# A change to a kernel

A Trainium2 kernel in raw Bass. Each change is traced through the code before it is run; then its result is given, and at the end why.

## The inputs

From the reference program:

~~~python
D_MODEL = 2048
BATCH = 1
SEQ = 256
DEPTH = 1
DEC_BATCH = 8
DEC_SEQ = 16
PAST_LEN = 256
CHUNK = 64
N_META = 16
H_ATT = 4
DQK_ATT = 128
DV_ATT = 256
H_M = 4
DQK_M = 128
DV_M = 256
D_FF = 4 * D_MODEL
N_BUCKETS = 32
MAX_DISTANCE = 128
Q_BLOCK = 128
M_BLOCK = 64
EPS = 1e-6
NEG = -1e30
ATT_QK = H_ATT * 2 * DQK_ATT
ATT_V = H_ATT * DV_ATT
M_QK = H_M * DQK_M
M_V = H_M * DV_M
N_IN = 2 * ATT_QK + ATT_V + 2 * M_QK + M_V + 2 * H_M + M_V
kernel_name = 'hymba_diffattn_mlstm_stream_step'
_drawn_inputs = setup_inputs
def setup_inputs(seed: int = 0) -> dict:
    key = jax.random.key(seed)
    ks = jax.random.split(key, 32)
    f32 = jnp.float32
    def nrm(k, shape, s):
        return s * jax.random.normal(k, shape, f32)
    return {
        'x_prompt': nrm(ks[0], (BATCH, SEQ, D_MODEL), 1.0),
        'x_sample': nrm(ks[1], (DEC_BATCH, DEC_SEQ, D_MODEL), 1.0),
        'cache_k': nrm(ks[2], (DEPTH, DEC_BATCH, PAST_LEN, H_ATT, 2 * DQK_ATT), 1.0),
        'cache_v': nrm(ks[3], (DEPTH, DEC_BATCH, PAST_LEN, H_ATT, DV_ATT), 1.0),
        'state_C': nrm(ks[4], (DEPTH, DEC_BATCH, H_M, DV_M, DQK_M), 1.0),
        'state_n': nrm(ks[5], (DEPTH, DEC_BATCH, H_M, DQK_M), 1.0),
        'state_m': nrm(ks[6], (DEPTH, DEC_BATCH, H_M), 1.0),
        'meta_tokens': nrm(ks[7], (N_META, D_MODEL), 1.0),
        'rel_bias': nrm(ks[8], (N_BUCKETS, H_ATT), 0.5),
        'norm1_g': 1.0 + nrm(ks[9], (DEPTH, D_MODEL), 0.02),
        'w_in': nrm(ks[10], (DEPTH, D_MODEL, N_IN), D_MODEL ** -0.5),
        'b_i': nrm(ks[11], (DEPTH, H_M), 0.1),
        'b_f': 3.0 + nrm(ks[12], (DEPTH, H_M), 0.1),
        'q_norm_g': 1.0 + nrm(ks[13], (DEPTH, DQK_ATT), 0.02),
        'k_norm_g': 1.0 + nrm(ks[14], (DEPTH, DQK_ATT), 0.02),
        'lambda_q1': nrm(ks[15], (DEPTH, DQK_ATT), 0.1),
        'lambda_k1': nrm(ks[16], (DEPTH, DQK_ATT), 0.1),
        'lambda_q2': nrm(ks[17], (DEPTH, DQK_ATT), 0.1),
        'lambda_k2': nrm(ks[18], (DEPTH, DQK_ATT), 0.1),
        'subln_g': 1.0 + nrm(ks[19], (DEPTH, DV_ATT), 0.02),
        'mnorm_g': 1.0 + nrm(ks[20], (DEPTH, M_V), 0.02),
        'w_out': nrm(ks[21], (DEPTH, D_MODEL, D_MODEL), D_MODEL ** -0.5),
        'norm2_g': 1.0 + nrm(ks[22], (DEPTH, D_MODEL), 0.02),
        'w_up': nrm(ks[23], (DEPTH, D_MODEL, D_FF), D_MODEL ** -0.5),
        'w_down': nrm(ks[24], (DEPTH, D_FF, D_MODEL), D_FF ** -0.5),
    }
def setup_inputs(seed=0):
    import zlib
    import numpy as np
    out = dict(_drawn_inputs(seed))
    spreads = {}
    factors = {'q_norm_g': 4.987, 'k_norm_g': 2.852, 'subln_g': 5.732, 'mnorm_g': 8.0, 'norm2_g': 3.436}
    for name, (base, spread) in spreads.items():
        noise = np.random.default_rng([zlib.crc32(name.encode()), seed]).standard_normal(out[name].shape)
        drawn = base * np.exp(spread * noise) if base else spread * noise
        out[name] = __import__('jax').numpy.asarray(drawn.astype(out[name].dtype))
    for name, factor in factors.items():
        out[name] = (out[name] * factor).astype(out[name].dtype)
    return out
~~~

## The kernel

This version passes the check below. Parts that the changes do not touch are left out, as marked.

~~~python
import math
from contextlib import ExitStack
import concourse.bass as bass
from concourse import mybir
P = 128
D = 2048
KT = D // P
SEQ, BD, TD, PAST, META = 256, 8, 16, 256, 16
CHUNK = 64
NH, DQ, DV = 4, 128, 256
DFF = 4 * D
NS = BD * TD
NPR = META + SEQ
TOK = NS + NPR
ROWS = (NS, P, P, NPR - 2 * P)
STARTS = (NPR, 0, P, 2 * P)
SAMPLE = slice(NPR, TOK)
LIVE = slice(META, TOK)
TAIL = ROWS[3]
KEYS = PAST + TD
ATTW = NH * 2 * DQ
N_MQ = 2 * ATTW + NH * DV
N_GATE = N_MQ + 2 * NH * DQ + NH * DV
# ... lines 24 to 31 left out
QKEYS = (P + META, NPR)
# ... lines 33 to 49 left out
X_HALF = (P - META) // 2
# ... lines 51 to 59 left out
STEPS = [x for n in range(BD) for x in (n, ("p", n // 2, n % 2))]
# ... lines 61 to 73 left out
HEAD_AT = (("rows", 0), ("decay", 0), ("scores", 1), ("expo", 1), ("ksw", 1), ("states", 2), ("weigh", 3), ("cn", 4),
           ("take0", 4), ("take1", 5), ("take2", 5), ("take3", 6), ("num", 6), ("hsum", 6), ("cp", 7), ("og", 7),
           ("hroot", 8), ("hturn", 11), ("gate", 11))
EXPO_LATE, EXPO_TAIL = 3 * P, 5 * P
DVX = DV + 2
# ... lines 79 to 91 left out
    last = 4 * (T_HEADS - T_M) - 1
# ... lines 93 to 101 left out
    last = 4 * (T_OUT - T_HEADS - 1)
# ... lines 103 to 112 left out
Y_STARTS = (NPR, META, META + P)
Y_OUT = 2 * len(Y_PLAN)
Y_OUT_SUMMED = 2 * 2 * 4
LAST_IN_BANK = [("nout")] + [(x, *y, NH - 1) for x, y in (("num", (0,)), ("num", (1,)), ("num", (2,)), ("cp", ()),
# ... lines 117 to 128 left out
def plan_banks():
# ... lines 130 to 166 left out
    for _, what, h in HEAD_PLAN:
# ... lines 168 to 177 left out
        elif what == "num":
            for x in range(3):
                u.add(("num", x, h), (4, 0, 1)[x])
# ... lines 181 to 191 left out
def build(nc, x_prompt, x_sample, cache_k, cache_v, state_C, state_n, state_m, meta_tokens, rel_bias, norm1_g,
# ... lines 193 to 198 left out
    with ctx:
# ... lines 200 to 217 left out
        with ExitStack() as s:
            gz = sb("gz", [P, 4 * NH * DV], scope=s)
        with ExitStack() as s:
            av_rows = sb("av_rows", [P, 4, NH * DV], scope=s)
        C_rows = sb("C_rows", [P, BD, 2, P])
        C_T = sb("C_T", [P, BD, DVX])
# ... lines 224 to 229 left out
        o_rows = sb("o_rows", [P, 2, DV])
# ... lines 231 to 241 left out
        m0 = sb("m0", [NH, BD])
        m_out = sb("m_out", [NH, BD + 1])
        cols = sb("cols", [P, 2, 4, NH])
# ... lines 245 to 264 left out
        with ExitStack() as s:
            kc = sb("kc", [P, 2, ATTW], scope=s)
            vc = sb("vc", [P, 2, 2, NH * DV], scope=s)
# ... lines 268 to 277 left out
        with ExitStack() as s:
# ... lines 279 to 282 left out
            k_rows = sb("k_rows", [P, 4, P], scope=s)
            v_rows = sb("v_rows", [P, 4, DVX], scope=s)
            h_rows = sb("h_rows", [P, 3, DV], scope=s)
            k_sw = sb("k_sw", [P, BD, P], scope=s)
            expo = sb("expo", [P, 6 * P], scope=s)
            q_iw = sb("q_iw", [P, BD // 2, 2, 2 * TD], scope=s)
            swm = sb("swm", [P, NH, BD], scope=s)
            k_swp = sb("k_swp", [P, 3, P], scope=s)
            C_pout = sb("C_pout", [P, 2, P], scope=s)
            n_in = sb("n_in", [BD * NH, P], scope=s)
            nT = sb("nT", [P, BD, NH], scope=s)
# ... lines 294 to 296 left out
            bmask = sb("bmask", [P, BD], scope=s)
# ... lines 298 to 309 left out
        def S(name):
            if name not in names:
                names[name] = sem(name)
            return names[name]
# ... lines 314 to 318 left out
        def filled(ins, key):
            ins.then_inc(full[uses[key][0]], 1)
# ... lines 321 to 350 left out
        def split_hi(e, pair, j, after=None):
# ... lines 352 to 362 left out
        def split_lo(e, pair, j, after=None):
# ... lines 364 to 370 left out
        def mm_tile(e, pair, j, hi, lo, before=None, after=None, at=slice(0, TOK), used=None, each=None):
# ... lines 372 to 394 left out
        def mm_out(e, t, after=None):
# ... lines 396 to 442 left out
        def mm_down(e, g, c2, half, tail=False):
# ... lines 444 to 456 left out
            for kq in range(4):
                pair, j = g * KT + 4 * c2 + (T_MLP // 2 + KT // 2 + 2 * half + kq // 2), kq % 2
                for qs in ((0,), (1,), (2, 3)) if tail and kq == 3 else ((0,), (1,), (2,), (3,)):
# ... lines 460 to 470 left out
        def _(e):
# ... lines 472 to 479 left out
            dma(xn[0:META, 1, later], meta_tokens[:, later], "x_small")
            e.wait_ge(S("tail_zero"), 2)
            dma(xn[0:TAIL, 3, later], x_prompt[0, 2 * P - META:SEQ, later], "x_small")
# ... lines 483 to 511 left out
            for h in range(NH):
# ... lines 513 to 515 left out
                for i in range(2):
                    dma(bias_p[:, h, i * QKEYS[0]:i * QKEYS[0] + QKEYS[i]],
                        bass.AP(tensor=bias_rows.tensor, offset=at - META - P * i,
# ... lines 519 to 526 left out
            with nc.allow_non_contiguous_dma("small"):
                dma(m_sample[0].rearrange("b h -> h b"), m_out[:, 0:BD], "m_stored")
                dma(m_prompt[0].rearrange("o h -> h o"), m_out[:, BD:BD + 1], "m_stored")
# ... lines 530 to 533 left out
            dma(vp[2 * P:NPR], av_rows[0:TAIL, 3], "v_stored")
            for b in range(1, BD):
# ... lines 536 to 578 left out
            dma(n_sample[0].rearrange("b h d -> (b h) d"), n_out[0:BD * NH], "n_stored")
            dma(n_prompt[0, 0], n_out[BD * NH:], "n_stored")
# ... lines 581 to 600 left out
        def _(e):
            xs, xp = x_sample.rearrange("b t d -> (b t) d"), x_prompt[0]
            for c in range(4):
                cs, there = slice(4 * c * P, 4 * (c + 1) * P), S(f"x_in{c}")
                if c == 0:
                    e.dma_start(xn[0:META, 1, cs], meta_tokens[:, cs]).then_inc(there, 16)
                e.dma_start(xn[:, 0, cs], xs[:, cs]).then_inc(there, 16)
                if c == 0:
                    e.dma_start(xn[META:META + X_HALF, 1, cs], xp[0:X_HALF, cs]).then_inc(there, 16)
# ... lines 610 to 651 left out
        def _(e):
            e.preload_act_table_set("natural_log_exp_and_others")
            e.dma_start(g1_rows[:], norm1_g[0].rearrange("(k p) -> k p", p=P)).then_inc(S("g1_in"), 16)
            for c in range(4):
                cs = slice(4 * c * P, 4 * (c + 1) * P)
                e.dma_start(xn[:, 2, cs], x_prompt[0, P - META:2 * P - META, cs]).then_inc(S(f"x_in{c}"), 16)
                at = 0 if c else X_HALF
                e.dma_start(xn[META + at:P, 1, cs], x_prompt[0, at:P - META, cs]).then_inc(S(f"x_in{c}"), 16)
                if c == 0:
                    e.wait_ge(S("tail_zero"), 1)
                    e.dma_start(xn[0:TAIL, 3, cs], x_prompt[0, 2 * P - META:SEQ, cs]).then_inc(S("x_in0"), 16)
# ... lines 663 to 670 left out
            def square_rows(r):
                e.activation(gz[0:ROWS[r], 0:D], xn[0:ROWS[r], r], ACT.Square,
                             accum_out=st4[0:ROWS[r], 0, r:r + 1]).then_inc(S("x_squared"), 1)
# ... lines 674 to 706 left out
            def qk_norm(t, q):
                u = t - T_AV
                cols = pair_cols(u)
                if q == 0:
                    if u:
                        done(e, ("n", u - 1, 1))
                    e.activation(n_sq[:, :, cols], zt[:, 2 * u:2 * u + 2, cols], ACT.Square).then_inc(S("n_squared"), 1)
                elif q == 2:
                    read_out(e, ("n", u, 0), ("n", u, 1))
                    e.activation(n_root[:, :, cols], n_mean[:, :, cols], ACT.Ln).then_inc(S("n_logged"), 1)
# ... lines 717 to 719 left out
                    e.activation(n_y[:, :, cols], n_root[:, :, cols], ACT.Exp, scale=-0.5).then_inc(S("n_rooted"), 1)
                    e.wait_ge(S("n_rooted"), u + 1)
                    e.activation(n_root[:, :, cols], n_y[:, :, cols], ACT.Square).then_inc(S("n_y2"), 1)
            for t in range(T_AV, T_M):
                split_hi(e, (t + 1) // 2, (t + 1) % 2, after=lambda q: qk_norm(t, q))
            def att_work():
                for slot, what, n in ATT_PLAN:
                    yield slot
                    step = STEPS[n] if what in ("exp", "turn", *OUT_STEPS) else None
                    if what == "ko":
# ... lines 730 to 735 left out
                        taken(e.activation(ko[0:TAIL, 3], b[0:TAIL, 3 * P:4 * P], ACT.Copy), ("ko", n))
# ... lines 737 to 742 left out
                        e.dma_start(kp[2 * P:NPR, cs], ko[0:TAIL, 3]).then_inc(S("ko_out"), 16)
                    elif what == "keys":
                        i = 2 * n[1]
                        k = take(e, ("kT", n[0], i))
                        if n[0]:
                            done(e, ("s", n[0] - 1, 1))
                        taken(e.activation(kT[:, 2 * i:2 * i + 2].rearrange("p c k -> p (c k)"), k[:], ACT.Copy),
                              ("kT", n[0], i))
                    elif what == "exp":
                        nk = keys_of(step)
                        e.wait_ge(S("neg_max"), n + 1)
                        for c in range(2):
                            last = e.activation(s_sb[:, c, 0:nk], s_sb[:, c, 0:nk], ACT.Exp, bias=smx[:, 1, c:c + 1],
                                                accum_out=smx[:, 2, c:c + 1])
                        last.then_inc(S("p_made"), 1)
                    elif what == "turn":
                        w = take(e, ("w", step))
                        if n >= 2:
                            done(e, ("o", STEPS[n - 2]))
                        parts = w_parts(step)
                        wide = [x for x in parts if x[1] == P]
                        ins = e.activation(wT[:, n % 2, 0:len(wide)].rearrange("p a q -> p (a q)"),
                                           w[:, 0:len(wide) * P], ACT.Copy)
                        if len(wide) < len(parts):
                            x = len(wide)
                            ins = e.activation(wT[0:TAIL, n % 2, x], w[0:TAIL, x * P:(x + 1) * P], ACT.Copy)
                        taken(ins, ("w", step))
                    elif what == "osum":
                        o = take(e, ("o", step))
                        if n >= 2:
                            done(e, ("oT", STEPS[n - 2]))
                        e.activation(o_rows[:, n % 2], o[:, 0:DV], ACT.Square,
                                     accum_out=ocol[:, n % 2, 0:1]).then_inc(S("o_squared"), 1)
                    elif what == "oroot":
                        c = ocol[:, n % 2]
                        e.wait_ge(S("o_meaned"), n + 1)
                        e.activation(c[:, 2:3], c[:, 1:2], ACT.Ln).then_inc(S("o_logged"), 1)
                        e.wait_ge(S("o_logged"), n + 1)
                        e.activation(c[:, 3:4], c[:, 2:3], ACT.Exp, scale=-0.5).then_inc(S("o_rooted"), 1)
                        e.wait_ge(S("o_scaled"), n + 1)
                        o = take(e, ("o", step))
                        taken(e.activation(o_rows[:, n % 2], o[:, 0:DV], ACT.Copy, scale=c[:, 5:6]), ("o", step))
                    elif what == "oturn":
                        b = take(e, ("oT", step))
                        for half in range(2):
                            bh = b[:, half * P:(half + 1) * P]
                            if is_stream(step):
                                at = NPR + step * TD
                                ins = e.activation(zt[:, half:8:2, at:at + TD],
                                                   bh.rearrange("p (h q) -> p h q", q=32)[:, :, 0:TD], ACT.Copy,
                                                   scale=g_sub[:, half:half + 1])
                            else:
                                _, h, i = step
                                at = META + i * P
                                ins = e.activation(zt[:, 2 * h + half, at:at + P], bh, ACT.Copy,
                                                   scale=g_sub[:, half:half + 1])
                        taken(ins, ("oT", step))
            side = Side(att_work())
            for t in range(T_M, T_HEADS):
                split_hi(e, (t + 1) // 2, (t + 1) % 2, after=lambda q: side())
            side.finish()
            def head_work():
                for slot, what, h in HEAD_PLAN:
# ... lines 806 to 811 stand in the diff
                                done(e, ("cp", h - 1))
                            e.activation(v_rows[:, 0:3, half * P:half * P + P],
                                         b[:, 0:3 * P].rearrange("p (r n) -> p r n", n=P), ACT.Copy)
                            ins = e.activation(v_rows[0:TAIL, 3, half * P:half * P + P], b[0:TAIL, 3 * P:4 * P],
                                               ACT.Copy)
                            taken(ins, (f"vn{half}", h))
                    elif what == "expo":
                        e.wait_ge(S("expo_pre"), h + 1)
                        for lo, hi_, r, n in ((0, P, 0, P), (P, EXPO_LATE, 1, P),
                                              (EXPO_LATE + P - META, EXPO_TAIL, 2, P),
                                              (EXPO_TAIL + P - TAIL, EXPO_TAIL + P, 3, TAIL)):
                            last = e.activation(expo[0:n, lo:hi_], expo[0:n, lo:hi_], ACT.Exp,
                                                bias=cols[0:n, 0, r, h:h + 1])
                        last.then_inc(S("expo_exp"), 1)
                    elif what == "states":
                        for i in range(4):
                            b = take(e, ("ct", h, i))
                            ins = e.activation(C_T[:, 2 * i:2 * i + 2, 0:DV], b[:].rearrange("p (s d) -> p s d", d=DV),
                                               ACT.Copy)
                            taken(ins, ("ct", h, i))
                    elif what == "hsum":
                        if h:
                            done(e, ("hT", 1, h - 1))
                            e.wait_ge(S("h_scaled"), h)
                        e.wait_ge(S("h_step"), 9 * h + 2)
                        for x in range(3):
                            b = take(e, ("num", x, h))
                            last = e.activation(h_rows[:, x], b[:, 0:DV], ACT.Square, accum_out=hc[:, 0, x:x + 1])
                        last.then_inc(S("h_squared"), 1)
                    elif what == "og":
                        if h:
                            e.wait_ge(S("og_log"), h)
                        e.wait_ge(S(f"mo_in{h % 2}"), 16 * (h // 2 + 1))
                        e.activation(og_abs[:], vo[:, 2:4], ACT.Abs).then_inc(S("og_step"), 1)
                        e.wait_ge(S("og_step"), 3 * h + 1)
                        e.activation(og_abs[:], og_abs[:], ACT.Exp, scale=-1.0).then_inc(S("og_step"), 1)
                        e.wait_ge(S("og_step"), 3 * h + 2)
                        e.activation(og_abs[:], og_abs[:], ACT.Ln, bias=1.0).then_inc(S("og_step"), 1)
                    elif what == "hroot":
                        e.wait_ge(S("h_meaned"), h + 1)
                        e.activation(hc[:, 5], hc[:, 4], ACT.Ln).then_inc(S("h_logged"), 1)
                        e.wait_ge(S("h_logged"), h + 1)
                        e.activation(hc[:, 6], hc[:, 5], ACT.Exp, scale=-0.5).then_inc(S("h_rooted"), 1)
                        e.wait_ge(S("og_log"), h + 1)
                        e.activation(vo[:, 2:4], vo[:, 2:4], ACT.Exp).then_inc(S("og_made"), 1)
                        e.wait_ge(S("h_scaled"), h + 1)
                        for x in range(3):
                            b = take(e, ("num", x, h))
                            taken(e.activation(h_rows[:, x], b[:, 0:DV], ACT.Copy, scale=hc[:, 8, x:x + 1]),
                                  ("num", x, h))
                    elif what == "mix":
                        read_out(e, ("hT", 0, h), ("hT", 1, h))
                        e.wait_ge(w_used, 4 * (T_OUT - 1) + 3 + h // 2)
                        for x in range(2):
                            e.activation(a_hi[:, 8 + 2 * h + x, LIVE], m1[:, h + 4 * x, LIVE],
                                         ACT.Copy).then_inc(S("mix_hi_made"), 1)
                    elif what == "att_mix":
                        e.wait_ge(w_used, 4 * (T_OUT - 1) + h + 1)
                        read_out(e, *[("oT", a) for a in STEPS])
                        for k in range(4 * h, 4 * h + 4):
# ... lines 872 to 929 left out
        def _(e):
# ... lines 931 to 934 left out
            e.memset(zt[:, 0:8, 0:META], 0.0).then_inc(S("z_set"), 1)
# ... lines 936 to 984 left out
            spans = [(NPR + n * TD, TD) for n in range(BD)] + [(0, NPR)]
            per = lambda x: x[0:NH, SAMPLE].rearrange("h (b t) -> h b t", t=TD)
            def gate(n):
# ... lines 988 to 1007 left out
                elif n == 8:
                    for s_, (at, w) in enumerate(spans):
                        last = e.tensor_tensor_scan(mrow[0:NH, at:at + w], lf[0:NH, at:at + w], ipre[0:NH, at:at + w],
                                                    m0[:, s_:s_ + 1] if s_ < BD else 0.0, ALU.add, ALU.max)
# ... lines 1012 to 1015 left out
                elif n == 11:
                    step(tt(per(swrow), per(arow), per(crow)[:, :, TD - 1:TD].to_broadcast([NH, BD, TD]), ALU.add))
                    step(ts(swrow[0:NH, 0:NPR], arow[0:NH, 0:NPR], crow[0:NH, NPR - 1:NPR], None, ALU.add))
                elif n == 12:
                    tt(iwrow[0:NH, 0:NS].rearrange("h (b t) -> h b t", t=TD), per(crow),
                       m0[:].rearrange("h (b o) -> h b o", o=1).to_broadcast([NH, BD, TD]),
                       ALU.add).then_inc(S("rows_ready"), 1)
                    e.tensor_copy(m_out[:, 0:BD], per(mrow)[:, :, TD - 1]).then_inc(S("m_out_made"), 1)
                    e.tensor_copy(m_out[:, BD:BD + 1], mrow[0:NH, NPR - 1:NPR]).then_inc(S("m_out_made"), 1)
                elif n == 17:
                    b = take(e, "gcols")
                    cols16 = cols[:].rearrange("p a r h -> p (a r) h")
# ... lines 1028 to 1031 left out
                    e.tensor_copy(cols16[0:TAIL, 3], psum16[0:TAIL, 3])
                    taken(e.tensor_copy(cols16[0:TAIL, 7], psum16[0:TAIL, 7]), "gcols")
# ... lines 1034 to 1063 left out
            def qk_norm(t, q):
                u = t - T_AV
                cols = pair_cols(u)
                if q == 0 and u >= 2:
                    take_av(u - 2)
                elif q == 1:
                    for x in range(2):
                        b = take(e, ("n", u, x))
                        ins = ts(n_mean[:, x, cols], b[:, cols], 1.0 / DQ, EPS, ALU.mult, ALU.add)
                        taken(ins, ("n", u, x))
                elif q == 3:
                    e.wait_ge(S("n_y2"), u + 1)
                    stt(n_root[:, :, cols], n_root[:, :, cols], -0.5, n_mean[:, :, cols], ALU.mult,
                        ALU.mult).then_inc(S("n_nwt"), 1)
                    e.wait_ge(S("n_nwt"), 2 * u + 1)
                    stt(n_y[:, :, cols], n_root[:, :, cols], 1.5, n_y[:, :, cols], ALU.add, ALU.mult).then_inc(S("n_nwt"), 1)
                    e.wait_ge(S("n_nwt"), 2 * u + 2)
                    pair = zt[:, 2 * u:2 * u + 2, cols]
                    stt(pair, pair, (g_q if u < 4 else g_k)[:, 0:1], n_y[:, :, cols], ALU.mult,
                        ALU.mult).then_inc(S("n_done"), 1)
            def take_av(n):
# ... lines 1085 to 1087 left out
                taken(e.tensor_copy(av_rows[0:TAIL, 3, cs], b[0:TAIL, 3 * P:4 * P]), ("av", n))
# ... lines 1089 to 1133 left out
            def att_work():
                for slot, what, n in ATT_PLAN:
# ... lines 1136 to 1161 left out
                    elif what == "osum":
                        c = ocol[:, n % 2]
                        e.wait_ge(S("o_squared"), n + 1)
                        ts(c[:, 1:2], c[:, 0:1], 1.0 / DV, EPS, ALU.mult, ALU.add).then_inc(S("o_meaned"), 1)
# ... lines 1166 to 1208 left out
            def decay(h):
                if h:
                    done(e, ("num", 2, h - 1))
                c = cB[:, h]
                e.tensor_copy(C_T[:, :, DV:DVX], nT[:, :, h:h + 1].to_broadcast([P, BD, DVX - DV]))
                tt(expo[:, 0:P], c[:, SAMPLE], gmask[:, 1], ALU.add)
                tt(expo[:, P:2 * P - META], c[:, META:P], gmask[:, 0, META:P], ALU.add)
                e.tensor_copy(expo[:, 2 * P - META:EXPO_LATE], c[:, P:NPR])
                late = EXPO_LATE + P - META
                tt(expo[:, late:late + P], c[:, P:2 * P], gmask[:, 0], ALU.add)
                e.tensor_copy(expo[:, late + P:EXPO_TAIL], c[:, 2 * P:NPR])
                tt(expo[0:TAIL, EXPO_TAIL + P - TAIL:], c[0:TAIL, 2 * P:NPR], gmask[0:TAIL, 0, 0:TAIL],
# ... lines 1221 to 1225 left out
            def weigh(h):
                sx = take(e, ("sx", h))
                e.wait_ge(S("expo_exp"), h + 1)
                tt(expo[:, 0:128], expo[:, 0:128], sx[:, 0:128], ALU.mult)
                late, tail = expo[:, EXPO_LATE + P - META:EXPO_TAIL], expo[0:TAIL, EXPO_TAIL + P - TAIL:]
                tt(late, late, sx[:, 128:272], ALU.mult)
                taken(tt(tail, tail, sx[0:TAIL, 272:288], ALU.mult), ("sx", h))
                sy = take(e, ("sy", h))
                taken(tt(expo[:, P:EXPO_LATE], expo[:, P:EXPO_LATE], sy[:, META:NPR], ALU.mult), ("sy", h))
            def state_keys(h):
                read_out(e, ("kn", h))
                if h:
                    done(e, ("cp", h - 1))
                tt(k_sw[:], k_rows[:, 0:1].to_broadcast([P, BD, P]),
                   swm[:, h].rearrange("p (s o) -> p s o", o=1).to_broadcast([P, BD, P]), ALU.mult)
                for r in range(2):
                    ts(k_swp[:, r], k_rows[:, r + 1], cols[:, 1, r + 1, h:h + 1], None, ALU.mult)
                ts(k_swp[0:TAIL, 2], k_rows[0:TAIL, 3], cols[0:TAIL, 1, 3, h:h + 1], None,
                   ALU.mult).then_inc(S("k_sw_made"), 1)
            one_h = S("h_step")
            def h_step(ins, h, n):
                ins.then_inc(one_h, 1)
                e.wait_ge(one_h, 9 * h + n)
            def h_mean(h):
                if h:
                    read_out(e, *[("num", x, h - 1) for x in range(3)])
                for x in range(3):
                    b = take(e, ("num", x, h))
                    ins = ts(hc[:, 1, x:x + 1], b[:, DV:DV + 1], -1.0, emcol[:, x, h:h + 1], ALU.mult, ALU.max)
                h_step(ins, h, 1)
                for x in range(3):
                    d = hc[:, 1, x:x + 1]
                    ins = tt(d, bank[uses["num", x, h][0]][:, DV:DV + 1], d, ALU.max)
                h_step(ins, h, 2)
                h_step(e.reciprocal(hc[:, 2], hc[:, 1]), h, 3)
                h_step(tt(hc[:, 3], hc[:, 2], hc[:, 2], ALU.mult), h, 4)
                e.wait_ge(S("h_squared"), h + 1)
                h_step(tt(hc[:, 3], hc[:, 3], hc[:, 0], ALU.mult), h, 5)
                ts(hc[:, 4], hc[:, 3], 1.0 / DV, EPS, ALU.mult, ALU.add).then_inc(S("h_meaned"), 1)
            def h_newton(h):
                e.wait_ge(S("h_rooted"), h + 1)
                h_step(tt(hc[:, 7], hc[:, 6], hc[:, 6], ALU.mult), h, 6)
                h_step(tt(hc[:, 7], hc[:, 7], hc[:, 4], ALU.mult), h, 7)
                h_step(ts(hc[:, 7], hc[:, 7], -0.5, 1.5, ALU.mult, ALU.add), h, 8)
                h_step(tt(hc[:, 7], hc[:, 7], hc[:, 6], ALU.mult), h, 9)
                tt(hc[:, 8], hc[:, 7], hc[:, 2], ALU.mult).then_inc(S("h_scaled"), 1)
            def new_state(h, i):
                b = take(e, ("cn", h, i))
                for half in range(2):
                    for x in range(2):
                        s_, at = 2 * i + x, (2 * half + x) * P
                        ins = stt(C_rows[:, s_, half], C_rows[:, s_, half],
                                  iwB[:, h, TD * s_ + TD - 1:TD * s_ + TD], b[:, at:at + P], ALU.mult, ALU.add)
                taken(ins, ("cn", h, i))
            def new_rest(h):
                b = take(e, ("cp", h))
                if h:
                    e.wait_ge(S("Cp_stored"), 16 * h)
                e.tensor_copy(C_pout[:].rearrange("p a d -> p (a d)"), b[:, 0:DV]).then_inc(S("Cp_made"), 1)
                tt(n_new[:, 0:BD, h], nT[:, :, h], iwB[:, h, TD - 1::TD], ALU.mult).then_inc(S("n_decayed"), 1)
                e.wait_ge(S("n_decayed"), h + 1)
                tt(n_new[:, 0:BD, h], n_new[:, 0:BD, h], b[:, DV:DV + BD], ALU.add)
                taken(e.tensor_copy(n_new[:, BD, h:h + 1], b[:, DV + BD:DV + BD + 1]), ("cp", h))
            def enter():
# ... lines 1290 to 1299 stand in the diff
                e.wait_ge(S("swm_made"), 1)
                read_out(e, "nT")
            def head_work():
                for slot, what, h in HEAD_PLAN:
                    yield slot
                    vo = None if what == "take" else mvo[:, h % 2]
                    if what == "enter":
                        enter()
                    elif what == "att_mix":
                        for k in range(4 * h, 4 * h + 4):
                            e.wait_ge(S("mix_hi_made"), k + 1)
                            tt(a_lo[:, k, LIVE], zt[:, k, LIVE], a_hi[:, k, LIVE].bitcast(F32),
                               ALU.subtract).then_inc(S("mix_lo_made"), 1)
                    elif what == "rows":
                        b = take(e, ("kn", h))
                        if h:
                            done(e, ("cp", h - 1))
                        e.tensor_copy(k_rows[:, 0:3], b[:, 0:3 * P].rearrange("p (r n) -> p r n", n=P))
                        taken(e.tensor_copy(k_rows[0:TAIL, 3], b[0:TAIL, 3 * P:4 * P]), ("kn", h))
                    elif what == "decay":
                        decay(h)
                    elif what == "weigh":
                        weigh(h)
                    elif what == "hsum":
                        h_mean(h)
                    elif what == "hroot":
                        h_newton(h)
                    elif what == "ksw":
                        state_keys(h)
                    elif what == "take":
                        new_state(*h)
                    elif what == "cp":
                        new_rest(h)
                    elif what == "og":
                        e.wait_ge(S("og_step"), 3 * h + 3)
                        stt(vo[:, 2:4], vo[:, 2:4], 0.0, og_abs[:], ALU.min, ALU.subtract).then_inc(S("og_log"), 1)
                    elif what == "gate":
                        e.wait_ge(S("og_made"), h + 1)
                        for x in range(2):
                            b = take(e, ("hT", x, h))
                            ins = stt(m1[:, h + 4 * x, LIVE], b[:, LIVE], g_m[:, 2 * h + x:2 * h + x + 1],
                                      vo[:, 2 + x, LIVE], ALU.mult, ALU.mult)
                            taken(ins, ("hT", x, h))
                    elif what == "mix":
                        read_out(e, ("hT", 0, h), ("hT", 1, h))
                        for x in range(2):
                            k = 8 + 2 * h + x
                            e.wait_ge(S("mix_hi_made"), k + 1)
                            tt(a_lo[:, k, LIVE], m1[:, h + 4 * x, LIVE], a_hi[:, k, LIVE].bitcast(F32),
                               ALU.subtract).then_inc(S("mix_lo_made"), 1)
                    elif what == "nout":
                        b = take(e, "nout")
                        taken(e.tensor_copy(n_out[:], b[0:9 * NH, 0:P]), "nout")
            stream(T_HEADS, T_OUT2, Side(head_work()))
            e.wait_ge(S("Cp_stored"), 16 * NH)
            e.wait_ge(S("n_stored"), 32)
            def new_x(t, q):
                for k in x2_due(t, q):
                    e.wait_ge(S("x2_hi_made"), k + 1)
                    stt(x2g_lo[:, k, LIVE], x2_bank(k)[:, LIVE], g2[:, k:k + 1], x2g_hi[:, k, LIVE].bitcast(F32),
                        ALU.mult, ALU.subtract).then_inc(S("x2_lo_made"), 1)
# ... lines 1361 to 1431 left out
        def _(e):
            def mm(out, lhsT, rhs, start, stop):
                return e.matmul(out, lhsT, rhs, start=start, stop=stop, skip_group_check=True)
            def turn(key, blocks):
# ... lines 1436 to 1439 left out
                filled(last, key)
            def row_blocks(tile):
                return [(r * P, tile[:, STARTS[r]:STARTS[r] + ROWS[r]]) for r in range(4)]
            e.wait_ge(S("consts"), 3)
            def turn_x(ks):
                for k in ks:
# ... lines 1446 to 1449 left out
                    filled(last, ("xT", k))
# ... lines 1451 to 1466 left out
            for r in range(4):
                last = mm(b[:, STARTS[r]:STARTS[r] + ROWS[r]], ones[:], diag[:, r, 0:ROWS[r]], True, True)
            filled(last, "rstd")
            e.wait_ge(S("gw_lo_made"), 1)
            b = fill(e, "gates")
            for k in range(KT):
                mm(b[:, 0:TOK], gw_hi[:, 8 * k:8 * k + P], a_hi[:, k], k == 0, False)
                mm(b[:, 0:TOK], gw_hi[:, 8 * k:8 * k + P], a_lo[:, k], False, False)
                last = mm(b[:, 0:TOK], gw_lo[:, 8 * k:8 * k + P], a_hi[:, k], False, k == KT - 1)
            filled(last, "gates")
            def gate_work():
                for slot, what, n in GATE_PLAN:
                    yield slot
                    if what == "lam":
                        e.wait_ge(S("lam_prod"), 1)
                        b = fill(e, "lam")
                        filled(mm(b[:, 0:2], ones[:], lamp[:], True, True), "lam")
                    elif what == "rb":
                        e.wait_ge(S("rb_b_made"), 1)
                        for h in range(NH):
                            rows = slice(BUCKETS * h, BUCKETS * (h + 1))
                            b = fill(e, ("rb", h, n))
                            filled(mm(b[:, 0:NPR], rb_b[rows], oh[rows, NPR * n:NPR * (n + 1)], True, True), ("rb", h, n))
                    elif n == 17:
                        e.wait_ge(S("rows_exp"), 3)
                        b = fill(e, "gcols")
                        for x, at in enumerate((NPR, META, META + P)):
                            e.transpose(b[0:P, 32 + NH * x:32 + NH * (x + 1)], emrow[0:NH, at:at + P], ident[0:NH, 0:NH])
                        for a, row in enumerate((arow, swrow)):
                            for r in range(4):
                                last = e.transpose(b[0:ROWS[r], 4 * (4 * a + r):4 * (4 * a + r) + NH],
                                                   row[0:NH, STARTS[r]:STARTS[r] + ROWS[r]], ident[0:NH, 0:NH])
                        filled(last, "gcols")
# ... lines 1500 to 1506 left out
            def qk_sums(t, q):
# ... lines 1508 to 1510 left out
                elif q == 1:
                    e.wait_ge(S("n_squared"), u + 1)
                    for x in range(2):
                        b = fill(e, ("n", u, x))
                        filled(mm(b[:, pair_cols(u)], ones[:], n_sq[:, x, pair_cols(u)], True, True), ("n", u, x))
# ... lines 1516 to 1518 left out
            def turn_rows(key, tile):
# ... lines 1520 to 1522 left out
                filled(last, key)
            for t in range(T_AV, T_M):
                mm_tile(e, t // 2, t % 2, a_hi, a_lo, after=lambda q: qk_sums(t, q))
            def scores(n, b):
                if is_stream(b):
                    read_out(e, *[("kT", b, i) for i in range(4)])
                for c in range(2):
                    s_ = fill(e, ("s", b, c))
                    if is_stream(b):
                        q0 = NPR + b * TD
                        for h in range(NH):
# ... lines 1534 to 1536 left out
                            mm(out[:, 0:PAST], q, kT[:, hc], True, True)
                            last = mm(out[:, PAST:KEYS], q, zt[:, 8 + hc, q0:q0 + TD], True, True)
                    else:
                        _, h, i = b
                        hc, q0 = 2 * h + c, META + i * P
                        last = mm(s_[:, 0:QKEYS[i]], zt[:, hc, q0:q0 + P], zt[:, 8 + hc, 0:QKEYS[i]], True, True)
                    filled(last, ("s", b, c))
            def turn_weights(n, b):
# ... lines 1545 to 1547 left out
                    src = w_new[:, b % 2] if at is None else w_sb[:, n % 2, at:at + width]
                    last = e.transpose(w[0:width, x * P:(x + 1) * P], src, ident[:])
                filled(last, ("w", b))
            def out(n, b):
                o = fill(e, ("o", b))
                read_out(e, ("w", b))
                parts = w_parts(b)
                if is_stream(b):
                    e.wait_ge(S(f"vc_in{b % 2}"), 16 * (b // 2 + 1))
                    for x, (at, width) in enumerate(parts):
                        for h in range(NH):
                            cs = slice(h * DV, (h + 1) * DV)
                            v = av_rows[:, 0, cs] if at is None else vc[:, b % 2, x, cs]
                            last = mm(o[32 * h:32 * h + 32, 0:DV], wT[:, n % 2, x, 32 * h:32 * h + 32], v,
                                      x == 0, x == 2)
                else:
                    _, h, i = b
                    for x, (at, width) in enumerate(parts):
                        last = mm(o[:, 0:DV], wT[0:width, n % 2, x], av_rows[0:width, 1 + x, h * DV:(h + 1) * DV],
                                  x == 0, x == len(parts) - 1)
                filled(last, ("o", b))
            def turn_out(n, b):
                read_out(e, ("o", b))
                turn(("oT", b), [(half * P, o_rows[:, n % 2, half * P:(half + 1) * P]) for half in range(2)])
            def att_work():
                for slot, what, n in ATT_PLAN:
                    yield slot
                    if what == "av":
                        turn_av(n)
                    elif what == "ko":
                        e.wait_ge(S("n_done"), 5 + n // 2)
                        turn_rows(("ko", n), zt[:, 8 + n])
                    elif what == "keys":
                        b, part = n
                        e.wait_ge(S("kc_in"), 16 * (b + 1))
                        for i in (2 * part, 2 * part + 1):
                            turn(("kT", b, i), [(x * P, kc[:, x % 2, (2 * i + x // 2) * P:(2 * i + x // 2 + 1) * P])
                                                for x in range(4)])
                    elif what == "scores":
                        e.wait_ge(S("n_done"), 8)
                        scores(n, STEPS[n])
                    elif what == "turn":
                        turn_weights(n, STEPS[n])
                    elif what == "out":
                        out(n, STEPS[n])
                    elif what == "oturn":
                        turn_out(n, STEPS[n])
            side = Side(att_work())
            for t in range(T_M, T_HEADS):
                mm_tile(e, t // 2, t % 2, a_hi, a_lo, at=LIVE if live_only(t) else slice(0, TOK), after=lambda q: side())
            side.finish()
            def numerators(h):
                read_out(e, ("vn0", h), ("vn1", h), ("sx", h), ("sy", h), *[("ct", h, i) for i in range(4)])
                e.wait_ge(S("q_iw_made"), h + 1)
                s_cols, late, tail = expo[:, 0:P], EXPO_LATE, EXPO_TAIL
                b = fill(e, ("num", 0, h))
                mm(b[:, 0:DVX], s_cols, v_rows[:, 0], True, False)
                for x in range(2):
                    for j in range(4):
                        ins = mm(b[32 * j:32 * j + 32, 0:DVX], q_iw[:, j, x], C_T[:, 2 * j + x], False, x == 1)
# ... lines 1608 to 1618 stand in the diff
                    turn(("hT", x, h), [(at, h_rows[:, r, x * P:(x + 1) * P])
                                        for r, at in enumerate((NPR, META, META + P))])
            def new_state(h):
                e.wait_ge(S("k_sw_made"), h + 1)
                banks = [fill(e, ("cn", h, i)) for i in range(4)]
                for half in range(2):
                    for i in range(4):
                        rows = slice(32 * i, 32 * i + 32)
                        last = mm(banks[i][:, 2 * half * P:2 * (half + 1) * P], v_rows[rows, 0, half * P:(half + 1) * P],
                                  k_sw[rows, 2 * i:2 * i + 2].rearrange("p s d -> p (s d)"), True, True)
                        if half:
                            filled(last, ("cn", h, i))
            def new_rest(h):
# ... lines 1632 to 1644 stand in the diff
                    yield slot
                    if what == "enter":
                        e.wait_ge(acc_free, T_M + 8)
                        e.wait_ge(S("ml_in"), 16 * 5)
                        turn("nT", [(0, n_in[:])])
                    elif what == "rows":
                        e.wait_ge(S(f"mv_in{h % 2}"), 16 * (h // 2 + 1))
                        turn_rows(("kn", h), m1[:, 4 + h])
                        for x in range(2):
                            turn_rows((f"vn{x}", h), mvo[:, h % 2, x])
                    elif what == "scores":
                        q, k = m1[:, h], m1[:, 4 + h]
                        b = fill(e, ("sx", h))
                        mm(b[:, 0:128], k[:, SAMPLE], q[:, SAMPLE], True, True)
                        mm(b[:, 128:272], k[:, 128:256], q[:, 128:272], True, True)
                        filled(mm(b[0:TAIL, 272:288], k[:, 256:272], q[:, 256:272], True, True), ("sx", h))
                        b = fill(e, ("sy", h))
                        filled(mm(b[:, META:NPR], k[:, 0:128], q[:, META:272], True, True), ("sy", h))
                    elif what == "states":
                        e.wait_ge(S("C_in"), 32 * (h + 1))
                        for i in range(4):
                            turn(("ct", h, i), [(x * P, C_rows[:, (4 * i + x) // 2, x % 2]) for x in range(4)])
                    elif what == "num":
                        numerators(h)
                    elif what == "cn":
                        new_state(h)
                    elif what == "cp":
                        new_rest(h)
                    elif what == "hturn":
                        turn_heads(h)
                    elif what == "nout":
                        read_out(e, ("cp", NH - 1))
                        b = fill(e, "nout")
                        filled(e.transpose(b[0:9 * NH, 0:P], n_new[:].rearrange("p b h -> p (b h)"), ident[:]), "nout")
            side = Side(head_work())
            for t in range(T_HEADS, T_OUT):
                mm_tile(e, t // 2, t % 2, a_hi, a_lo, at=LIVE if live_only(t) else slice(0, TOK), after=lambda q: side())
            for t in range(T_OUT, T_OUT2):
                mm_out(e, t, after=lambda t, q: side())
            side.finish()
            def new_x(t, q):
                for k in x2_due(t, q):
                    e.wait_ge(S("y_added"), Y_OUT // 2 + 3 * (k // 4) + 3)
                    if k % 4 == 3:
                        e.wait_ge(S("x2_lo_made"), k - 2 if k < KT - 1 else 12)
                    for r in range(3):
                        last = e.transpose(x2_bank(k)[:, Y_STARTS[r]:Y_STARTS[r] + P], y_rows[:, r, k * P:(k + 1) * P],
                                           ident[:])
                    last.then_inc(S("x2_turned"), 1)
            for t in range(T_OUT2, T_MLP):
                mm_out(e, t, after=new_x)
            def spread_rstd(q):
                if q == 1:
                    e.wait_ge(S("y_diag_made"), 1)
                    for r in range(3):
                        last = mm(bank[0][:, Y_STARTS[r]:Y_STARTS[r] + P], ones[:], n_y[:, 0, r * P:(r + 1) * P], True, True)
                    last.then_inc(S("rstd2_spread"), 1)
            x2_there = lambda k: e.wait_ge(S("x2_lo_made"), k + 1)
            def up_pair(g, i, afters=(None, None), first=False):
                for j in range(2):
# ... lines 1705 to 1720 left out
            for c2 in range(2):
                for half in range(2):
                    mm_down(e, GROUPS - 1, c2, half, tail=c2 == 1 and half == 1)
# ... lines 1724 to 1734 left out
def prompt_mask():
    import numpy as np
    pos = np.arange(NPR)
    chunk = np.where(pos < META, -1, (pos - META) // CHUNK)
    m = np.where(chunk[None, :] <= chunk[:, None], 0.0, NEG).astype(np.float32)
    return m[META:META + 2 * P].reshape(2, P, NPR)
# ... lines 1741 to 1746 left out
def stream_of_row():
    import numpy as np
    return ((np.arange(P)[:, None] // TD) == np.arange(BD)[None, :]).astype(np.float32)
# ... lines 1750 to 1752 left out
OUTS = [(1, SEQ, D), (BD, TD, D), (1, 1, NPR, NH, 2 * DQ), (1, 1, NPR, NH, DV), (1, 1, NH, DV, DQ),
        (1, 1, NH, DQ), (1, 1, NH), (1, BD, TD, NH, 2 * DQ), (1, BD, TD, NH, DV), (1, BD, NH, DV, DQ),
        (1, BD, NH, DQ), (1, BD, NH)]
# ... lines 1756 to 1772 left out
~~~

## The check

Each version is built for the chip and then run in the instruction-level simulator with its race detector on. The run must end, and the outputs must be finite and agree with the reference within bounds. A version can fail by a data race, a semaphore race, a deadlock, NaN or inf, wrong values, a read of memory that it has not written, or a refusal by the build. The simulator fills memory that was never written with NaN and refuses most reads of bytes that still belong to an earlier tile. The race detector takes semaphore waits and drains, with what follows from them, as order. Queue order serves between TensorE's matmuls and transposes, except in the row-tile case below; on another engine it does not order a compute instruction's write after an earlier compute instruction's read, whatever the distance. It also counts as data races, when nothing orders them, two engines on one PSUM bank and 32-partition quadrant, reads included; two matmuls from different row tiles of one tiling mode into one bank and quadrant; and two Pool instructions in which different Q7 cores both read or both write the same 16 partitions, the cores being counted from each operand's start partition. A wait on an engine's compute instruction covers its earlier compute instructions. Most reads of SBUF or PSUM bytes last written under another tensor's name are refused, padding included.

## Change 1, to the kernel above

~~~diff
--- before.py
+++ after.py
@@ -806,6 +806,8 @@
                     yield slot
                     vo = None if what == "take" else mvo[:, h % 2]
                     if what == "rows":
+                        if h == 0:
+                            e.wait_ge(S("swm_made"), 1)
                         for half in range(2):
                             b = take(e, (f"vn{half}", h))
                             if h:
@@ -1290,10 +1292,15 @@
                 e.wait_ge(S("ml_in"), 16 * 5)
                 b = take(e, "nT")
                 taken(e.tensor_copy(nT[:].rearrange("p b h -> p (b h)"), b[:, 0:BD * NH]), "nT")
-                e.memset(v_rows[:, :, DV:DVX], 1.0)
+                e.memset(v_rows[:, 3], 0.0).then_inc(S("pads_zero"), 1)
+                e.memset(k_rows[:, 3], 0.0).then_inc(S("pads_zero"), 1)
+                e.memset(k_swp[:, 2], 0.0).then_inc(S("pads_zero"), 1)
+                e.memset(expo[:, EXPO_TAIL:], 0.0).then_inc(S("pads_zero"), 1)
+                e.wait_ge(S("pads_zero"), 4)
+                e.memset(v_rows[:, 0:3, DV:DVX], 1.0)
+                e.memset(v_rows[0:TAIL, 3, DV:DVX], 1.0)
                 e.memset(q_iw[:], 0.0)
                 e.memset(expo[:, EXPO_LATE:EXPO_LATE + P - META], 0.0)
-                e.memset(expo[0:TAIL, EXPO_TAIL:EXPO_TAIL + P - TAIL], 0.0)
                 for h in range(NH):
                     last = ts(swm[:, h], bmask[:], cols[:, 1, 0, h:h + 1], None, ALU.mult)
                 last.then_inc(S("swm_made"), 1)
@@ -1608,11 +1615,11 @@
                 filled(ins, ("num", 0, h))
                 b = fill(e, ("num", 1, h))
                 mm(b[:, 0:DVX], expo[:, P:2 * P], v_rows[:, 1], True, False)
-                filled(mm(b[:, 0:DVX], expo[0:META, late:late + P], v_rows[0:META, 2], False, True), ("num", 1, h))
+                filled(mm(b[:, 0:DVX], expo[:, late:late + P], v_rows[:, 2], False, True), ("num", 1, h))
                 b = fill(e, ("num", 2, h))
                 mm(b[:, 0:DVX], expo[:, 2 * P:3 * P], v_rows[:, 1], True, False)
                 mm(b[:, 0:DVX], expo[:, late + P:late + 2 * P], v_rows[:, 2], False, False)
-                filled(mm(b[:, 0:DVX], expo[0:TAIL, tail:tail + P], v_rows[0:TAIL, 3], False, True), ("num", 2, h))
+                filled(mm(b[:, 0:DVX], expo[:, tail:tail + P], v_rows[:, 3], False, True), ("num", 2, h))
             def turn_heads(h):
                 read_out(e, *[("num", x, h) for x in range(3)])
                 for x in range(2):
@@ -1632,13 +1639,11 @@
                 b = fill(e, ("cp", h))
                 for half in range(2):
                     for r in range(1, 4):
-                        n = ROWS[r]
-                        mm(b[:, half * P:(half + 1) * P], v_rows[0:n, r, half * P:(half + 1) * P],
-                           k_swp[0:n, r - 1], half == 0 and r == 1, r == 3)
+                        mm(b[:, half * P:(half + 1) * P], v_rows[:, r, half * P:(half + 1) * P],
+                           k_swp[:, r - 1], half == 0 and r == 1, r == 3)
                 mm(b[:, DV:DV + BD], k_rows[:, 0], swm[:, h], False, True)
                 for r in range(1, 4):
-                    n = ROWS[r]
-                    last = mm(b[:, DV + BD:DV + BD + 1], k_rows[0:n, r], cols[0:n, 1, r, h:h + 1], False, r == 3)
+                    last = mm(b[:, DV + BD:DV + BD + 1], k_rows[:, r], cols[:, 1, r, h:h + 1], False, r == 3)
                 filled(last, ("cp", h))
             def head_work():
                 for slot, what, h in HEAD_PLAN:
~~~

### Trace

1. The diff hunk by hunk.
- Hunk 1 (ScalarE, "rows"): adds `e.wait_ge(S("swm_made"), 1)` at h == 0, before the writes of v_rows.
- Hunk 2 (VectorE, `enter`): four memsets over all 128 partitions (v_rows[:, 3], k_rows[:, 3], k_swp[:, 2], expo[:, 640:768]), each raising the new semaphore pads_zero. A wait for 4 follows. The ones memset of v_rows is split in two, and the old memset of expo[0:16, 640:752] goes.
- Hunk 3 (TensorE, `numerators`): the second matmul of num 1 goes from 16 contraction rows to 128, and so does the last matmul of num 2.
- Hunk 4 (TensorE, `new_rest`): the C matmuls and the n matmuls for r = 1..3 now contract over 128 rows. The operands are v_rows, k_swp, k_rows and cols[:, 1, r, h].

2. Hunk 1: can ScalarE write v_rows while the memset of v_rows[:, 3] still runs? VectorE issues that memset, then the swm loop whose `last.then_inc(S("swm_made"), 1)` comes after it. A wait on an engine's compute instruction covers its earlier compute instructions, so the wait for 1 orders the memset before ScalarE's write to v_rows[0:16, 3, 0:128]. For h = 1..3 there is no new wait, but no new memset either, and `done(e, ("cp", h - 1))` holds ScalarE back until the previous reads end.

3. Can this wait lock up? swm_made depends on ml_in, on the nT bank that TensorE fills at its own "enter", and on cols. ScalarE's next line is `b = take(e, (f"vn{half}", h))`. TensorE fills vn0 after its "enter" turn, so ScalarE already sat behind that turn. VectorE's `enter` needs nothing that ScalarE makes in "rows" or later in the head work. The slot numbers of the plan's start are left out. On the printed lines no cycle appears.

4. Hunk 2, writes against writes on VectorE. The memset of v_rows[:, 3] overlaps `e.memset(v_rows[0:TAIL, 3, DV:DVX], 1.0)`; `e.wait_ge(S("pads_zero"), 4)` stands between them. The four increments all come from VectorE, once, so the count reaches exactly 4. The ones memset for r = 0..2 touches other bytes. Later, `tensor_copy(k_rows[0:TAIL, 3], ...)`, the write of `k_swp[0:TAIL, 2]` and decay's write of expo[0:16, 752:768] all stand behind that same wait. These are ordered.

5. Do the memsets hit attention buffers that still have readers, since scoped tensors share space? VectorE's `take(e, "nT")` waits for a TensorE turn issued after TensorE's `side.finish()` of the attention work, so earlier TensorE reads are covered. TensorE itself waited on ScalarE's takes of the weights and outputs. In the earlier version VectorE wrote v_rows, q_iw and expo at this very place, and k_rows soon after. The scope's exact addresses and some of the stores are in left-out lines. Nothing printed shows an open reader.

6. Removed memset: was expo[0:16, 640:752] zero still needed? `e.memset(expo[:, EXPO_TAIL:], 0.0)` covers columns 640 to 767 on all partitions, and decay then overwrites only [0:16, 752:768]. ScalarE's exp on the tail runs on n = 16 rows, columns 752..768. `weigh` multiplies only `expo[0:TAIL, EXPO_TAIL + P - TAIL:]`. Rows 16..127 stay zero for h = 0, 1, 2 and 3.

7. Hunk 3, num 1: late = 384, so the operand is expo[:, 384:512] with v_rows[:, 2]. Columns 384..495 are zeroed on all partitions by `e.memset(expo[:, EXPO_LATE:EXPO_LATE + P - META], 0.0)`. Columns 496..511 are queries 128..143 against keys 128..255. Is a key after the query zero there? decay adds `gmask[:, 0]` to c[:, 128:256] from column 496 on, on all 128 partitions, ScalarE applies exp from 496 to 640 on n = 128 rows, and `weigh` multiplies by sx[:, 128:272]. gmask's construction is left out. The earlier num 2 contracts keys 128..255 over columns 512..640 of the same block, which needs the same causal mask to be right. So the added rows 16..127 contribute zero times a finite v, and v_rows[:, 2] is filled on 128 rows by ScalarE's copy of `b[:, 0:3 * P]` and by the ones memset.

8. Num 2: expo[:, 640:768] has zero on rows 16..127, and v_rows[:, 3] has zero there too, since ScalarE writes v_rows[0:TAIL, 3] only. Zero times zero adds nothing. The ones in columns 256..257 are on rows 0..15 only. TensorE's order behind the memsets comes from the `read_out` of sx and sy, whose VectorE instructions follow them.

9. Hunk 4, C part: r = 1, 2 use 128 rows as before, with `n = ROWS[r]` = 128. r = 3 uses v_rows[:, 3] and k_swp[:, 2]. `state_keys` writes k_swp[0:TAIL, 2] alone, so rows 16..127 hold the memset's zeros. Both sides are finite and the sum is unchanged.

10. Hunk 4, n part: `mm(b[:, DV + BD:DV + BD + 1], k_rows[:, r], cols[:, 1, r, h:h + 1], False, r == 3)`. For r = 1, 2 this is as before. For r = 3 the moving operand is cols[:, 1, 3, h] on all 128 partitions. Who writes partitions 16..127 of that plane? cols16 merges a and r, so plane (1, 3) is index 7. Its printed writer is `e.tensor_copy(cols16[0:TAIL, 7], psum16[0:TAIL, 7])`, rows 0..15 only. Its source agrees: the gcols transposes for r = 3 write `b[0:ROWS[r], ...]`, 16 rows. None of the four new memsets names cols.

11. Could an unseen line fill those rows? Lines 1028 to 1031 sit just before the tail copies, and VectorE's early memsets are partly left out. Every earlier reader of the tail planes (r = 3) stays inside 16 rows: exp's bias `cols[0:n, 0, r, h:h + 1]` with n = TAIL, `cols[0:TAIL, 1, 3, h:h + 1]` in state_keys, and the old n matmul. No printed line needs or makes a value below row 16.

12. Does k_rows being zero there save it? k_rows[16:128, 3] is zero from the memset, since "rows" writes 0:TAIL only. The memory of cols that was never written holds NaN, and 0 × NaN is NaN. A TensorE column sums over all 128 contraction rows, so bank column DV + 8 = 264 becomes NaN on all 128 output partitions at h = 0, and again at h = 1..3.

13. Is it NaN or a refused read? cols is made by `sb("cols", [P, 2, 4, NH])` without a scope. gz and av_rows, closed before it, take 16,384 bytes per partition each. C_rows (8,192 bytes) and C_T (8 × 258 × 4 = 8,256 bytes), 16,448 together, come between them and cols. If the space is handed out in order, cols lies past both old scopes in fresh memory. Left-out scopes cannot be excluded, in which case the read would be refused instead.

14. Where the NaN goes: `e.tensor_copy(n_new[:, BD, h:h + 1], b[:, DV + BD:DV + BD + 1])` carries it to n_new, "nout" turns it into n_out, and n_prompt is stored from `n_out[BD * NH:]`.

15. Weighing: the ordering of the new memsets closes, and so do the expo, v_rows and k_swp paddings. The one pad left out is cols[16:128, 1, 3, :], read on every schedule at the first "cp". The expectation is NaN in the prompt's n state. A refused read of stale bytes is the weaker alternative, and a pass would require a fill of cols in the omitted lines.

Verdict before the run: it produces NaN or inf (chance of passing: 12 in 100).

### Result

The version read memory that it had not written, or went out of bounds.

~~~text
RuntimeError: Attempt to read data for sbuf tensor cols (id: 36) accessed memory that's partially uninitialized
~~~

## Trying a fix

Steps 10 and 12 name this fault. The message's tensor cols is the matmul operand `cols[:, 1, r, h:h + 1]` at r = 3. "Partially uninitialized" fits rows 0 to 15 written by the `cols16[0:TAIL, 7]` copy and rows 16 to 127 written by no printed line.

~~~diff
--- before.py
+++ after.py
@@ -1027,4 +1027,6 @@
                 elif n == 17:
                     b = take(e, "gcols")
+                    e.memset(cols[:, 1, 3], 0.0).then_inc(S("pads_zero"), 1)
+                    e.wait_ge(S("pads_zero"), 1)
                     cols16 = cols[:].rearrange("p a r h -> p (a r) h")
                     psum16 = b[:, 0:32].rearrange("p (a h) -> p a h", h=NH)
@@ -1297,5 +1299,5 @@
                 e.memset(k_swp[:, 2], 0.0).then_inc(S("pads_zero"), 1)
                 e.memset(expo[:, EXPO_TAIL:], 0.0).then_inc(S("pads_zero"), 1)
-                e.wait_ge(S("pads_zero"), 4)
+                e.wait_ge(S("pads_zero"), 5)
                 e.memset(v_rows[:, 0:3, DV:DVX], 1.0)
                 e.memset(v_rows[0:TAIL, 3, DV:DVX], 1.0)
~~~

The memset fills all 128 rows of the plane before the tail copy restores rows 0 to 15, and a wait orders the two writes. pads_zero now reaches 5: one in the gate work, four in `enter`, whose wait is raised to match. TensorE reads cols behind k_sw_made. No space or semaphore is added. The remaining risk is a reader, in left-out lines, of bytes under the wider memsets in `enter`. Chance of passing: 82 in 100.

The patched version passed the check.

The run confirms that a zero fill of the tail plane of `cols`, ordered before the tail copy, closes the fault; the patched version was not run on a chip. It is a cure and keeps every widened matmul, at the price of one more memset and wait on VectorE. No run tested the raised count of 5 alone. The feared reader under the memsets in `enter` did not show as a fault.

## Why change 1 failed

The rule comes from the message: in a matmul like this one, bytes that were never written may not be read, whatever the other operand holds. The change zeroed `k_rows[:, 3]` but not its partner. In the kernel before the change, `n = ROWS[r]` held both operands of the n matmul to 16 rows at r = 3.

On a chip (not run) the zeros in `k_rows` would cancel any finite leftover, while a leftover NaN or infinity would reach the prompt's n state. Harm there is unsettled.

The trace in hindsight. The trace's forecast was right about the access, though the read was refused before any NaN spread. Step 10 decided it: it asked who writes the added partitions and found a 16-row writer. Step 15's "The expectation is NaN in the prompt's n state" is false as the first event, so steps 12 and 14 describe a spread that was not run. The verdict's "it produces NaN or inf" is false for the same reason. Step 13 rightly says that old bytes would be refused, but its choice between NaN and a refused read missed that this read is refused too when the bytes were never written. Step 13 guessed at the allocation order, and steps 5, 7 and 11 leaned on left-out lines. The result settles step 11's doubt: no hidden line fills all those rows. The patched version keeps the widened `numerators`, where the trace named no fault, and its pass bears out step 7's reading of the mask. Step 7's appeal to the earlier num 2 was weaker than it looked: columns 512 to 623 take columns 16 to 127 of `gmask[:, 0]`, while columns 496 to 511, which num 1 now reads on all rows, take columns 0 to 15.

To carry over. When a matmul's contraction is widened from a partial tile to 128 rows, find for both operands the write that fills the added partitions. Zeros in one operand do not make unwritten rows of the other readable.
